# A change to a kernel

A Trainium2 kernel in Tile. Each change is traced through the code before it is run; then its result is given, and at the end why.

## The inputs

From the reference program:

~~~python
D_MODEL = 2048
BATCH = 1
SEQ = 256
DEPTH = 1
CHUNK = 64
D_MIX = D_MODEL
NORM_EPS = 1e-6
DSA_WIDTH = D_MIX // 2
DSA_HEAD_DIM = 128
DSA_HEADS = DSA_WIDTH // DSA_HEAD_DIM
IDX_HEADS = 16
IDX_DIM = 64
TOPK_MAX = 256
ROPE_THETA = 10000.0
RWKV_WIDTH = D_MIX - DSA_WIDTH
RWKV_HEAD_DIM = 64
RWKV_HEADS = RWKV_WIDTH // RWKV_HEAD_DIM
DECAY_LORA = 64
AICL_LORA = 64
GATE_LORA = 160
GN_EPS = 64e-5
N_GROUPS = 4
EXPERTS_PER_GROUP = 4
N_EXPERTS = N_GROUPS * EXPERTS_PER_GROUP
TOP_K_IN_GROUP = 2
D_EXPERT = 512
DSA_SPLITS = (DSA_WIDTH, DSA_WIDTH, DSA_WIDTH, IDX_HEADS * IDX_DIM, IDX_DIM, IDX_HEADS)
RWKV_SPLITS = (RWKV_WIDTH, DECAY_LORA, RWKV_WIDTH, RWKV_WIDTH, AICL_LORA, GATE_LORA)
DSA_COLS = sum(DSA_SPLITS)
RWKV_COLS = sum(RWKV_SPLITS)
IN_COLS = DSA_COLS + RWKV_COLS
DEPTH_2 = 2
HEAD_DIM = 128
EPS = 1e-6
DN_QK_HEADS = 8
DN_V_HEADS = 16
DN_DK = 128
DN_DV = 128
DN_CONV = 4
DN_CHUNK = 64
SW_HEADS = 8
SW_PATTERNS = ((128, 1), (512, 4), (2048, 16))
def setup_inputs(seed=0):
    out = dict(first_inputs(seed))
    for name, value in second_inputs(seed + 1).items():
        if name != "x":
            out[name + "_2"] = value
    return out
def setup_inputs(seed=0):
    import zlib
    import numpy as np
    out = dict(_drawn_inputs(seed))
    spreads = {}
    factors = {'q_gain': 4.986,
     'k_gain': 6.255,
     'k_k': 21.787,
     'ln_x_w': 12.994,
     'ln_x_b': 27.634,
     'b_route_group': 8.0,
     'b_route_expert': 23.059,
     'g_ffn': 4.313,
     'dn_norm_w_2': 23.272,
     'norm_w_2': 2.985}
    for name, (base, spread) in spreads.items():
        noise = np.random.default_rng([zlib.crc32(name.encode()), seed]).standard_normal(out[name].shape)
        drawn = base * np.exp(spread * noise) if base else spread * noise
        out[name] = __import__('jax').numpy.asarray(drawn.astype(out[name].dtype))
    for name, factor in factors.items():
        out[name] = (out[name] * factor).astype(out[name].dtype)
    return out
~~~

## The kernel

This version passes the check below. Parts that the changes do not touch are left out, as marked.

~~~python
# ... lines 1 to 3 stand in the diff
import concourse.bass as bass
import concourse.tile as tile
from concourse import mybir
F = mybir.dt.float32
R = mybir.dt.float32r
I32 = mybir.dt.int32
U8 = mybir.dt.uint8
BF = mybir.dt.bfloat16
AF = mybir.ActivationFunctionType
OP = mybir.AluOpType
AX = mybir.AxisListType.X
S = 256
D = 2048
KD = D // 128
MAGIC = float(0x5F3759DF)
NEG = -1.0e30
TAKEN = -3.0e38
W_Q, W_K, W_V, W_QI, W_KI, W_WI = 0, 1024, 2048, 3072, 4096, 4160
W_R, W_DW, W_RK, W_RV, W_DA, W_DG = 4176, 5200, 5264, 6288, 7312, 7376
H_AQ, H_AK, H_AV, H_AZ, H_AB, H_AA = 0, 1024, 2048, 4096, 6144, 6160
H_BQ, H_BK, H_BV, H_BZ = 6176, 9248, 10272, 11296
MIX_TILES = ["da", "dg", "last"]
for _g in range(4):
    MIX_TILES += [("k", 2 * _g), ("k", 2 * _g + 1), ("v", 2 * _g), ("v", 2 * _g + 1),
                  ("r", 2 * _g), ("r", 2 * _g + 1)]
MIX_POS = {t: i for i, t in enumerate(MIX_TILES)}
HYB_TILES = []
# ... lines 31 to 34 left out
HYB_POS = {t: i for i, t in enumerate(HYB_TILES)}
SC_TILES = [(kind, i) for i in range(24) for kind in ("c", "u", "b", "z")]
SC_POS = {t: i for i, t in enumerate(SC_TILES)}
COLS = {}
_n = 0
for _name, _w in (("g_mix", 16), ("g_ffn", 16), ("norm0", 16), ("norm1", 16), ("mu", 27), ("w0", 8),
# ... lines 41 to 48 left out
    ROWS[_name] = (_n, _n + _w)
    _n += _w
N_ROWS = _n
CONST = {}
_n = 0
for _name, _w in (("ident", 128), ("ones", 128), ("incl", 128), ("strict", 128), ("iota", 128),
                  ("blk", 128), ("neg1u", 128), ("neg1l", 128), ("hsel", 8), ("wgt4", 4),
                  ("nsel", 16), ("up_dec", 128), ("lo_dec", 128)):
    CONST[_name] = (_n, _n + _w)
    _n += _w
N_CONST = _n
MASKS = {}
_n = 0
for _name, _w in [("rw", 512)] + [(f"u{b}", 128) for b in (2, 4, 8, 16, 32, 64)] + [("l32", 128)] + \
        [(f"l{b}", 128) for b in (2, 4, 8, 16)]:
    MASKS[_name] = (_n, _n + _w)
    _n += _w
N_MASKS = _n
class Net:
    def __init__(self, ctx, tc, A):
        self.ctx, self.tc, self.nc, self.A = ctx, tc, tc.nc, A
        nc = self.nc
        E = ctx.enter_context
        self.cp = E(tc.tile_pool(name="cp", bufs=1))
        self.hp = E(tc.tile_pool(name="hp", bufs=2))
        self.wp = E(tc.tile_pool(name="wp", bufs=4))
        self.sp = E(tc.tile_pool(name="sp", bufs=3))
# ... lines 76 to 81 stand in the diff
        return self.ps.tile([128, 512], F, name="bank", tag="bank")
    def c(self, name, p=128):
        a, b = CONST[name]
        return self.const[:p, a:b]
    def col(self, name, i=None, n=1):
        a, b = COLS[name]
        return self.cols[:, a:b] if i is None else self.cols[:, a + i:a + i + n]
    def row(self, name):
        a, b = ROWS[name]
        return self.rows[:, a:b]
    def mask(self, name):
        a, b = MASKS[name]
        return self.masks[:, a:b]
    def load_consts(self):
        nc, A = self.nc, self.A
        q = nc.gpsimd
        self.cols = self.cp.tile([128, N_COLS], F, name="cols")
        q.dma_start(self.cols, A["cols"])
        self.const = self.cp.tile([128, N_CONST], F, name="const")
        q.dma_start(self.const, A["const"])
        self.masks = self.cp.tile([128, N_MASKS], U8, name="masks")
        with self.tc.tile_pool(name="mk", bufs=1) as mk:
            m = mk.tile([128, N_MASKS], F, name="m")
            q.dma_start(m, A["masks"])
            q.tensor_copy(self.masks, m)
        self.rows = self.cp.tile([128, N_ROWS], F, name="rows")
        q.dma_start(self.rows, A["rows"].to_broadcast([128, N_ROWS]))
        self.ident = self.c("ident")
    def rsqrt(self, z, shape, tag, pool=None):
        nc = self.nc
        p, n = shape
        pool = pool or self.sm
        yi = pool.tile([p, n], I32, name="rq_i", tag=f"{tag}_i", bufs=1)
        t = pool.tile([p, n], F, name="rq_t", tag=f"{tag}_t", bufs=1)
        y = pool.tile([p, n], F, name="rq_y", tag=f"{tag}_y")
        nc.vector.tensor_scalar(yi, z.bitcast(I32), 1, None, op0=OP.logical_shift_right)
        nc.vector.tensor_scalar(yi, yi, -1.0, MAGIC, op0=OP.mult, op1=OP.add)
        y0 = yi.bitcast(F)
        for _ in range(3):
            nc.vector.tensor_tensor(out=t, in0=y0, in1=y0, op=OP.mult)
            nc.vector.scalar_tensor_tensor(t, t, -0.5, z, op0=OP.mult, op1=OP.mult)
            nc.vector.scalar_tensor_tensor(y, t, 1.5, y0, op0=OP.add, op1=OP.mult)
            y0 = y
        return y
    def transpose(self, out, in_):
        p = in_.shape[0]
        self.nc.tensor.transpose(out, in_, self.ident[:p, :p])
    def split(self, hi, lo, src, scale=None):
        nc = self.nc
        if scale is None:
            nc.scalar.activation(hi, src, AF.Copy)
            nc.vector.tensor_tensor(out=lo, in0=src, in1=hi.bitcast(F), op=OP.subtract)
        else:
            nc.scalar.activation(hi, src, AF.Copy, scale=scale)
            nc.vector.scalar_tensor_tensor(lo, src, scale, hi.bitcast(F), op0=OP.mult, op1=OP.subtract)
# ... lines 137 to 146 stand in the diff
        nc = self.nc
        ps = self.acc()[:m, :256]
        per = min(KD, 1024 // m)
        for k in range(KD):
            if k % per == 0:
                wh, wl = self.weights(src[:, k * m:(k + per) * m])
            s = slice(k % per * m, k % per * m + m)
            hh, hl = self.hT(k)
            nc.tensor.matmul(ps, wh[:, s], hh, start=(k == 0), stop=False)
            nc.tensor.matmul(ps, wh[:, s], hl, start=False, stop=False)
            nc.tensor.matmul(ps, wl[:, s], hh, start=False, stop=(k == KD - 1))
        return ps
    def project_ts(self, srcs, lhs):
        nc = self.nc
        out = [self.acc(), self.acc()]
        kn = 4 * srcs.shape[0]
        for k in range(kn):
            if k % 2 == 0:
                wh, wl = self.weights(srcs[k // 4, :, k % 4 * 512:k % 4 * 512 + 1024])
            s = slice(k % 2 * 512, k % 2 * 512 + 512)
            hh, hl = lhs(k)
            for t in range(2):
                ts = slice(t * 128, t * 128 + 128)
                nc.tensor.matmul(out[t], hh[:, ts], wh[:, s], start=(k == 0), stop=False)
                nc.tensor.matmul(out[t], hh[:, ts], wl[:, s], start=False, stop=False)
                nc.tensor.matmul(out[t], hl[:, ts], wh[:, s], start=False, stop=(k == kn - 1))
        return out
    def load_x(self):
        nc = self.nc
        xp = self.ctx.enter_context(self.tc.tile_pool(name="xp", bufs=1, side="right"))
# ... lines 177 to 179 left out
    def new_hT(self):
        hh = [self.hp.tile([128, 8, S], R, name="hh") for _ in range(2)]
        hl = [self.hp.tile([128, 8, S], R, name="hl") for _ in range(2)]
        self.hT_tiles = (hh, hl)
    def hT(self, k):
        hh, hl = self.hT_tiles
        return hh[k // 8][:, k % 8], hl[k // 8][:, k % 8]
    def start_norm(self):
        self.ssq = self.sm.tile([128, 2, 4], F, name="ssq")
    def norm_chunk(self, j, gain):
        nc = self.nc
        for t in range(2):
            junk = self.sm.tile([128, 512], BF, name="junk", bufs=1)
            nc.scalar.activation(junk, self.x[:, t, j * 512:j * 512 + 512], AF.Square,
                                 accum_out=self.ssq[:, t, j:j + 1])
        if gain is None:
            return
        for kk in range(0, 4, 2):
            pt = self.bank().rearrange("p (a b) -> p a b", a=2)
            for i in range(2):
                k = 4 * j + kk + i
                for t in range(2):
                    self.transpose(pt[:, i, t * 128:t * 128 + 128], self.x[:, t, k * 128:k * 128 + 128])
            for i in range(2):
                k = 4 * j + kk + i
                hh, hl = self.hT(k)
                self.split(hh, hl, pt[:, i], scale=self.col(gain, k))
    def end_norm(self, parts=4):
        nc = self.nc
        z = self.sm.tile([128, 2], F, name="z")
        nc.vector.tensor_reduce(out=z, in_=self.ssq[:, :, :parts], axis=AX, op=OP.add)
        nc.vector.tensor_scalar(z, z, 1.0 / D, 1e-6, op0=OP.mult, op1=OP.add)
        self.rstd = self.rsqrt(z, (128, 2), "rstd")
    def rstd_rows(self):
        nc = self.nc
        ps = self.bank()
        dg = self.sm.tile([128, 2, 128], F, name="dg", bufs=1)
        for t in range(2):
            nc.vector.tensor_scalar(dg[:, t], self.ident, self.rstd[:, t:t + 1], None, op0=OP.mult)
            nc.tensor.matmul(ps[:, t * 128:t * 128 + 128], self.c("ones"), dg[:, t], start=True, stop=True)
        self.rbc = self.sm.tile([128, S], F, name="rbc", bufs=1)
        nc.scalar.activation(self.rbc, ps[:, :S], AF.Copy)
    def from_x(self, gain):
        self.new_hT()
        self.start_norm()
        for j in range(4):
            self.norm_chunk(j, gain)
        self.end_norm()
    def add_out(self, chunks, lhs, gain, last):
        nc = self.nc
        for j in range(4):
# ... lines 231 to 234 left out
            if last:
                self.norm_chunk(j, gain)
    def tri_inverse(self, a4, form, pool):
# ... lines 238 to 240 left out
        first, second = (u4, t4) if form == "C" else (t4, u4)
# ... lines 242 to 244 left out
        nc.vector.tensor_tensor(out=first, in0=a4, in1=bc(neg), op=OP.mult)
        nc.vector.tensor_tensor(out=first, in0=first, in1=bc(self.ident), op=OP.add)
        nc.vector.transpose(out=flat(second), in_=flat(first))
        for b in (2, 4, 8, 16, 32, 64):
            hp = self.bank().rearrange("p (a b) -> p a b", a=4)
            for i in range(4):
                nc.tensor.matmul(hp[:, i], a4[:, i], t4[:, i] if form == "C" else u4[:, i],
                                 start=True, stop=True)
            hn = pool.tile([128, 4, 128], F, name="thn")
            nc.scalar.activation(hn, hp, AF.Copy, scale=-1.0)
# ... lines 255 to 270 left out
            elif b == 32:
                nc.vector.copy_predicated(t4, bc(self.mask("l32")), tp)
        return u4
    def rwkv_consts(self):
        nc, A = self.nc, self.A
        rp = self.rp
        self.mu1 = rp.tile([128, 27], F, name="mu1", bufs=1)
        nc.vector.tensor_scalar(self.mu1, self.col("mu"), -1.0, 1.0, op0=OP.mult, op1=OP.add)
        half = rp.tile([128, 24], F, name="halves", bufs=1)
        for i, n in enumerate(("w0", "a0", "k_a")):
            nc.vector.tensor_scalar(half[:, 8 * i:8 * i + 8], self.col(n), 0.5, None, op0=OP.mult)
# ... lines 282 to 287 left out
        for i in range(2):
            g = rp.tile([128, 4, 4, 128], F, name=f"G{i}", bufs=1)
            nc.gpsimd.memset(g, 0.0)
            self.G.append(g)
        self.g_next = 0
        self.st = []
        for i in range(2):
            t = rp.tile([128, 128], F, name=f"st{i}", bufs=1)
            nc.gpsimd.memset(t, 0.0)
            self.st.append(t)
    def shifted(self, tile_key, out, pad_tag="pad"):
        nc = self.nc
        i = MIX_POS[tile_key]
        ps = self.project_ws(self.A["w_mix"][i])
        pad = self.rp.tile([128, 257], F, name="pad", tag=pad_tag)
        nc.gpsimd.memset(pad[:, 0:1], 0.0)
        nc.vector.tensor_tensor(out=pad[:, 1:], in0=ps, in1=self.rbc, op=OP.mult)
        nc.scalar.activation(out, pad[:, 1:], AF.Copy, scale=self.mu1[:, i:i + 1])
        nc.vector.scalar_tensor_tensor(out, pad[:, :256], self.col("mu", i), out, op0=OP.mult, op1=OP.add)
        return out
    def rwkv_lora(self):
# ... lines 309 to 311 left out
        nc.scalar.activation(self.th[:64], self.th[:64], AF.Tanh)
        self.sg = []
        for n in ("dg", "last"):
            d = self.shifted(n, t("t_" + n))
            if n == "last":
                self.dsa_keys(d)
            nc.scalar.activation(d, d, AF.Tanh, scale=0.5)
            nc.vector.tensor_scalar(d, d, 0.5, 0.5, op0=OP.mult, op1=OP.add)
            self.sg.append(d)
# ... lines 321 to 327 left out
    def rwkv_group(self, g, kvr):
# ... lines 329 to 333 left out
        for i in range(2):
            sq = work("sq")
            nc.scalar.activation(sq, kvr["k", i], AF.Square, scale=self.col("k_k", 2 * g + i))
            nc.tensor.matmul(ss, self.c("hsel")[:, 4 * i:4 * i + 4], sq, start=(i == 0), stop=(i == 1))
# ... lines 338 to 342 left out
        for i in range(2):
# ... lines 344 to 347 left out
            gates.append(up)
# ... lines 349 to 351 left out
            nc.vector.scalar_tensor_tensor(kk, kf, self.col("k_k", p), bank[:, :S], op0=OP.mult, op1=OP.mult)
            ta, tw = work("ta"), work("tw")
            for o, rows, b in ((ta, slice(64, 128), self.a0h), (tw, slice(0, 64), self.w0h)):
                bank = self.bank()
                nc.tensor.matmul(bank[:, :S], up[rows, 0], self.th[rows], start=True, stop=True)
                nc.scalar.activation(o, bank[:, :S], AF.Tanh, scale=0.5, bias=b[:, p:p + 1])
# ... lines 358 to 369 left out
            for h in range(2):
                nc.scalar.activation(kr[:, 0, h], lp[:, h, :128], AF.Exp, bias=nlm[:, h])
                nc.scalar.activation(kr[:, 1, h], lp[:, h, 1:], AF.Exp, bias=nlm[:, h])
                nc.scalar.activation(kb[:, 0, h], lp[:, h, 1:], AF.Exp, bias=lp[:, h, 64:65], scale=-1.0)
# ... lines 374 to 382 left out
            nc.scalar.activation(kp, ta, AF.Identity, scale=self.kah[:, p:p + 1], bias=self.kac[:, p:p + 1])
# ... lines 384 to 386 left out
            nc.vector.scalar_tensor_tensor(rk, rf, self.col("r_k", p), kp, op0=OP.mult, op1=OP.mult)
# ... lines 388 to 391 left out
            bons.append(bon)
# ... lines 393 to 397 left out
            nc.scalar.activation(vk, bank.rearrange("p (a b) -> p a b", a=4), AF.Copy)
            G = self.G[self.g_next % 2]
            self.g_next += 1
            for ch in range(2):
                for h in range(2):
                    bank = self.bank()
                    hs = slice(64 * h, 64 * h + 64)
# ... lines 405 to 412 left out
            for ch in range(2):
# ... lines 414 to 416 left out
                for h in range(2):
                    hs = slice(64 * h, 64 * h + 64)
# ... lines 419 to 421 left out
                nc.scalar.activation(xs, bank[:, :128], AF.Copy, scale=-1.0)
                for h in range(2):
                    hs = slice(64 * h, 64 * h + 64)
# ... lines 425 to 431 left out
                for h in range(2):
                    hs = slice(64 * h, 64 * h + 64)
# ... lines 434 to 437 left out
                nc.scalar.activation(ytok[:, ch, 2 * i:2 * i + 2], yb[:, :128].rearrange("p (a b) -> p a b", a=2),
                                     AF.Copy)
                if ch == 0:
                    nc.tensor.matmul(yb[:, 128:256], vk[:, 2], vk[:, 0], start=True, stop=False)
                    nc.tensor.matmul(yb[:, 128:256], vk[:, 3], sa, start=False, stop=True)
                    for h in range(2):
                        hs = slice(64 * h, 64 * h + 64)
                        nc.scalar.activation(st[hs, hs], yb[hs, 128 + 64 * h:192 + 64 * h], AF.Copy, scale=ds[hs])
# ... lines 446 to 450 left out
        sq = tmp("ysq", (128, 8, 64), bufs=1)
        nc.scalar.activation(sq, y8, AF.Square)
        v = tmp("yv", (128, 8))
        nc.vector.tensor_reduce(out=v, in_=sq, axis=AX, op=OP.add)
# ... lines 455 to 458 left out
        for i in range(2):
# ... lines 460 to 465 left out
            nc.scalar.activation(y, bank[:, :S], AF.Identity, scale=self.col("ln_w", p), bias=self.col("ln_b", p))
# ... lines 467 to 471 left out
            self.split(yh[:, i], yl[:, i], y)
    def y_pair(self, pool):
        yh = pool.tile([128, 2, S], R, name="yh", bufs=self.y_bufs)
        yl = pool.tile([128, 2, S], R, name="yl", bufs=self.y_bufs)
        self.y_tiles.append((yh, yl))
# ... lines 477 to 480 left out
    def rope(self, dst, src, cos, sin, half, pool, tag):
        nc = self.nc
        n = src.shape[1]
        full = [128, n, 2 * half]
        b = pool.tile(full, F, name="rope_b", tag=tag)
# ... lines 486 to 504 left out
    def dsa_keys(self, kiwi):
# ... lines 506 to 508 left out
        bank = self.bank()
# ... lines 510 to 512 left out
        nc.scalar.activation(kt, bank[:, :S].rearrange("p (a b) -> p a b", a=2), AF.Copy)
# ... lines 514 to 516 left out
        bank = self.bank()
        for t in range(2):
            r = self.rti[:, t]
            self.rope(kd[:, t, 0:1], kt[:, t:t + 1, :64], r[:, :64], r[:, 64:], 32, dp, "rope_k")
            nc.scalar.activation(kd[:, t, 1], kd[:, t, 0], AF.Copy)
            self.transpose(bank[:, 128 * t:128 * t + 128], kd[:, t].rearrange("p a b -> p (a b)"))
        self.kiT = dp.tile([128, S], F, name="kiT")
        nc.scalar.activation(self.kiT, bank[:, :S], AF.Copy)
    def dsa_queries(self):
        nc, dp = self.nc, self.dp
        self.qiT = dp.tile([128, 8, S], F, name="qiT")
        for j in range(2):
            out = self.project_ts(self.A["w_dsa"][j], self.hT)
            for t in range(2):
                q = dp.tile([128, 8, 64], F, name="qa")
                nc.scalar.activation(q, out[t].rearrange("p (a b) -> p a b", a=8), AF.Copy, scale=self.rstd[:, t:t + 1])
# ... lines 533 to 538 left out
                nc.scalar.activation(self.qiT[:, 4 * j:4 * j + 4, 128 * t:128 * t + 128],
                                     bank.rearrange("p (a b) -> p a b", a=4), AF.Copy)
    def dsa_index(self):
        nc, dq = self.nc, self.dq
        self.sel = dq.tile([128, 2, S], F, name="sel")
        for t in range(2):
            n = 128 * t + 128
            sc = dq.tile([128, S], F, name="sc", bufs=2)
            for h in range(0, 16, 4):
                for i in range(2):
                    hs = slice(64 * i, 64 * i + 64)
# ... lines 550 to 564 left out
            for _ in range(8):
                nc.vector.max(m8, sc[:, :n])
                nc.vector.match_replace(sc[:, :n], m8, sc[:, :n], TAKEN)
            nc.vector.tensor_scalar(self.sel[:, t, :n], sc[:, :n], 0.9 * TAKEN, NEG, op0=OP.is_gt, op1=OP.mult)
    def dsa_values(self):
        nc = self.nc
        self.vt = self.dq.tile([128, 2, 1024], F, name="vt")
        for j in range(2):
            out = self.project_ts(self.A["w_dsa"][2 + j], self.hT)
            for t in range(2):
                nc.scalar.activation(self.vt[:, t, 512 * j:512 * j + 512], out[t], AF.Copy, scale=self.rstd[:, t:t + 1])
    def dsa_heads(self, i, j):
# ... lines 577 to 581 left out
        for t in range(2):
# ... lines 583 to 598 left out
            nc.scalar.activation(res[:, :, 128 * t:128 * t + 128], bank.rearrange("p (a b) -> p a b", a=4), AF.Copy)
# ... lines 600 to 612 left out
    def dsa_attend(self, j, qT, kT):
        nc, dq = self.nc, self.dq
        for h in range(0, 4, 2):
            po = self.bank().rearrange("p (a b) -> p a b", a=2)
            for t in range(2):
# ... lines 618 to 623 left out
                nc.vector.scalar_tensor_tensor(lg[:, :, :n], bank[:, :, :n], 128 ** -0.5,
                                               self.sel[:, t:t + 1, :n].to_broadcast([128, 2, n]),
# ... lines 626 to 634 left out
                nc.scalar.activation(pt[:, :, :t + 1], bank[:, :, :t + 1], AF.Copy)
# ... lines 636 to 641 left out
            self.split(yh, yl, po)
    def layer_mix(self):
        nc, A, pool = self.nc, self.A, self.tc.tile_pool
        self.new_hT()
        with pool(name="yp", bufs=4) as self.yp, pool(name="dp", bufs=1) as self.dp:
            with pool(name="xt", bufs=2) as xt:
                for q in range(4):
                    xT = xt.tile([128, 4, S], F, name="xT")
                    nc.scalar.dma_start(xT, A["xT"][:, 4 * q:4 * q + 4])
                    for kk in range(4):
                        k = 4 * q + kk
                        self.split(*self.hT(k), xT[:, kk], scale=self.col("g_mix", k))
                self.start_norm()
                for t in range(2):
                    x0 = xt.tile([128, D], F, name="x0")
                    nc.scalar.dma_start(x0, A["x"][:, t])
                    junk = xt.tile([128, D], BF, name="x0_sq", bufs=1)
                    nc.scalar.activation(junk, x0, AF.Square, accum_out=self.ssq[:, t, 0:1])
                self.end_norm(1)
# ... lines 661 to 670 left out
            with pool(name="dq", bufs=1) as self.dq:
# ... lines 672 to 679 left out
                self.new_hT()
                self.start_norm()
                self.add_out(wo[:, 0:2], lambda k: self.yT(8 + k), "g_ffn", True)
                self.end_norm()
    def route(self):
        nc, mp = self.nc, self.mp
        t_ = lambda n, shape, dt=F: mp.tile(list(shape), dt, name=n, bufs=1)
        wr = t_("wr", (128, KD * 20))
        nc.gpsimd.dma_start(wr, self.A["w_route"])
        wh, wl = t_("wrh", (128, KD * 20), R), t_("wrl", (128, KD * 20), R)
        self.split(wh, wl, wr)
        ps = self.bank()
        for k in range(KD):
            s = slice(20 * k, 20 * k + 20)
            hh, hl = self.hT(k)
            nc.tensor.matmul(ps[:20, :S], wh[:, s], hh, start=(k == 0), stop=False)
            nc.tensor.matmul(ps[:20, :S], wl[:, s], hh, start=False, stop=False)
            nc.tensor.matmul(ps[:20, :S], wh[:, s], hl, start=False, stop=(k == KD - 1))
        lt = t_("lt", (20, S))
        nc.scalar.activation(lt, ps[:20, :S], AF.Copy)
        lg = t_("rlg", (128, 2, 20))
        bank = self.bank()
# ... lines 702 to 707 left out
        def first_max(e, mx, out):
            m = t_(out + "_m", (128, 2, 1))
            o = t_(out, (128, 2, 4))
            nc.vector.tensor_tensor(out=o, in0=e, in1=bc4(mx), op=OP.is_equal)
            nc.vector.tensor_tensor(out=o, in0=o, in1=wgt, op=OP.mult)
            nc.vector.tensor_reduce(out=m, in_=o, axis=AX, op=OP.max)
            nc.vector.tensor_tensor(out=o, in0=o, in1=bc4(m), op=OP.is_equal)
# ... lines 715 to 727 left out
        self.oh = first_max(eg, reduced(eg, OP.max, "egm"), "oh")
        den = reduced(eg, OP.add, "den")
        le4 = t_("le4", (128, 2, 4, 4))
        nc.vector.tensor_tensor(out=le4, in0=lg[:, :, 4:].rearrange("p t (g e) -> p t e g", g=4),
                                in1=self.oh[:, :, None, :].to_broadcast([128, 2, 4, 4]), op=OP.mult)
        le = t_("le", (128, 2, 4))
        nc.vector.tensor_reduce(out=le, in_=le4, axis=AX, op=OP.add)
        ee = exps(le, "ee")
        o1 = first_max(ee, reduced(ee, OP.max, "eem"), "o1")
        e2 = t_("e2", (128, 2, 4))
        nc.vector.scalar_tensor_tensor(e2, o1, -2.0, ee, op0=OP.mult, op1=OP.add)
        m2 = reduced(e2, OP.max, "m2")
        o2 = first_max(e2, m2, "o2")
        nc.vector.scalar_tensor_tensor(den, m2, 1.0, den, op0=OP.add, op1=OP.mult)
        nc.vector.reciprocal(den, den)
        nc.vector.tensor_tensor(out=o2, in0=o2, in1=bc4(m2), op=OP.mult)
        nc.vector.tensor_tensor(out=o1, in0=o1, in1=o2, op=OP.add)
        nc.vector.tensor_tensor(out=o1, in0=o1, in1=bc4(den), op=OP.mult)
        self.rc = t_("rc", (128, 2, 4, 6))
        for t in range(2):
            for g in range(4):
                nc.vector.tensor_scalar(self.rc[:, t, g, 0:4], o1[:, t], self.oh[:, t, g:g + 1], None, op0=OP.mult)
            nc.vector.tensor_copy(self.rc[:, t, :, 4:6], self.rstd[:, t:t + 1, None].to_broadcast([128, 4, 2]))
        bank = self.bank()
        nc.tensor.matmul(bank[:, 0:4], self.c("strict"), self.oh[:, 0], start=True, stop=True)
        nc.tensor.matmul(bank[:, 4:8], self.c("strict"), self.oh[:, 1], start=True, stop=False)
        nc.tensor.matmul(bank[:, 4:8], self.c("ones"), self.oh[:, 0], start=False, stop=True)
        nc.tensor.matmul(bank[:, 8:12], self.c("ones"), self.oh[:, 0], start=True, stop=False)
        nc.tensor.matmul(bank[:, 8:12], self.c("ones"), self.oh[:, 1], start=False, stop=True)
        pl = t_("pl", (128, 2, 4))
        nc.vector.tensor_tensor(out=pl, in0=bank[:, :8].rearrange("p (a b) -> p a b", a=2), in1=self.oh, op=OP.mult)
        self.rank = reduced(pl, OP.add, "rank")
        big = t_("big", (128, 1))
# ... lines 761 to 854 stand in the diff
        self.sel4 = t_("nsel4", (4, 512))
        nc.gpsimd.dma_start(self.sel4, A["sel4"][:, 256:768])
        self.qsc = t_("qsc", (4, 1))
        nc.gpsimd.dma_start(self.qsc, A["q_scale"])
        ps = self.project_ws(A["w_ab"], 32)
        ab = t_("ab", (32, S))
        nc.vector.tensor_tensor(out=ab, in0=ps, in1=self.rbc[:32], op=OP.mult)
        bank = self.bank()
        for t in range(2):
            self.transpose(bank[:, 32 * t:32 * t + 32], ab[:, 128 * t:128 * t + 128])
        bank = bank[:, :64].rearrange("p (a b) -> p a b", a=2)
        row = lambda n: self.row(n)[:, None, :].to_broadcast([128, 2, 16])
        self.beta = t_("beta", (128, 2, 16))
        nc.scalar.activation(self.beta, bank[:, :, 0:16], AF.Tanh, scale=0.5)
        nc.vector.tensor_scalar(self.beta, self.beta, 0.5, 0.5, op0=OP.mult, op1=OP.add)
        self.hbeta = t_("hbeta", (128, 2, 16))
        nc.vector.tensor_scalar(self.hbeta, self.beta, 0.5, None, op0=OP.mult)
        z, e = t_("az", (128, 2, 16)), t_("ae", (128, 2, 16))
        nc.vector.tensor_tensor(out=z, in0=bank[:, :, 16:32], in1=row("dt_bias"), op=OP.add)
        nc.vector.tensor_scalar(e, z, -1.0, None, op0=OP.mult)
        nc.vector.tensor_tensor(out=e, in0=e, in1=z, op=OP.min)
        nc.scalar.activation(e, e, AF.Exp)
        nc.scalar.activation(e, e, AF.Ln, bias=1.0)
        nc.vector.scalar_tensor_tensor(z, z, 0.0, e, op0=OP.max, op1=OP.add)
        al = t_("al", (128, 16))
        nc.scalar.activation(al, self.row("a_log"), AF.Exp)
        nc.vector.scalar_tensor_tensor(z, z, -1.0, al[:, None, :].to_broadcast([128, 2, 16]), op0=OP.mult, op1=OP.mult)
        bank = self.bank()
# ... lines 883 to 886 left out
        nc.scalar.activation(self.gc, bank[:, :32].rearrange("p (a b) -> p a b", a=2), AF.Copy)
# ... lines 888 to 894 left out
        bank = self.bank()
# ... lines 896 to 898 left out
        nc.scalar.activation(self.gcT, bank[:16, :S], AF.Copy)
        self.hdn = t_("hdn", (128, 1))
        nc.vector.tensor_scalar(self.hdn, self.col("dn_norm"), 0.5, None, op0=OP.mult)
    def conv_silu(self, key, col, out):
        nc, dn = self.nc, self.dn
        ps = self.project_ws(self.A["w_hyb"][HYB_POS[key]])
        pad = dn.tile([128, S + 3], F, name="cpad", tag="work", bufs=5)
        nc.gpsimd.memset(pad[:, 0:3], 0.0)
        nc.vector.tensor_tensor(out=pad[:, 3:], in0=ps, in1=self.rbc, op=OP.mult)
        w = lambda j: self.col("dn_conv", 4 * col + j)
        y = dn.tile([128, S], F, name="cy", tag="work", bufs=5)
        nc.scalar.activation(y, pad[:, 0:S], AF.Copy, scale=w(0))
# ... lines 911 to 913 left out
        nc.scalar.activation(th, y, AF.Tanh, scale=0.5)
        nc.vector.scalar_tensor_tensor(out, th, 1.0, y, op0=OP.add, op1=OP.mult)
    def silu2(self, key, out, pool):
        nc = self.nc
        ps = self.project_ws(self.A["w_hyb"][HYB_POS[key]])
        z = pool.tile([128, S], F, name="zz", tag="work", bufs=5)
        nc.vector.tensor_tensor(out=z, in0=ps, in1=self.rbc, op=OP.mult)
        nc.scalar.activation(out, z, AF.Tanh, scale=0.5)
# ... lines 922 to 935 left out
    def delta_group(self, g, qk, v, z):
# ... lines 937 to 940 left out
        for i in range(4):
            sq = tmp("nsq", (128, S), tag="work", bufs=5)
            nc.scalar.activation(sq, flat[:, i], AF.Square)
            nc.tensor.matmul(ss, self.c("nsel")[:, 4 * i:4 * i + 4], sq, start=(i == 0), stop=(i == 3))
# ... lines 945 to 952 left out
        for hq in range(2):
# ... lines 954 to 957 left out
            nc.scalar.activation(kt, bank[:, :128], AF.Copy)
            gram = tmp("gram", (128, 2, 2, 128), bufs=1)
            for ch in range(2):
                cs = slice(128 * ch, 128 * ch + 128)
# ... lines 962 to 964 left out
                nc.scalar.activation(gram[:, :, ch], bank[:, :S].rearrange("p (a b) -> p a b", a=2), AF.Copy)
# ... lines 966 to 968 left out
            for i in range(2):
                h = 2 * hq + i
                H = 4 * g + h
# ... lines 972 to 975 left out
                for ch in range(2):
                    gs = self.gc[:, ch, H:H + 1]
                    cs = slice(128 * ch, 128 * ch + 128)
# ... lines 979 to 983 left out
                nc.scalar.activation(d[:, 2:4], d[:, 2:4], AF.Exp, scale=-1.0)
# ... lines 985 to 991 left out
                for ch in range(2):
                    nc.scalar.activation(vb[:, 2 * i + ch], bank[:, 128 * ch:128 * ch + 128], AF.Copy,
                                         scale=self.hbeta[:, ch, H:H + 1])
            u4 = self.tri_inverse(a4, "B", dn)
            ot = tmp("ot", (128, 4, 128))
            for i in range(2):
                h = 2 * hq + i
                H = 4 * g + h
# ... lines 1000 to 1002 left out
                nc.scalar.activation(vn, bank[:, 0:128], AF.Copy)
# ... lines 1004 to 1007 left out
                nc.scalar.activation(st, bank[:, 128:256], AF.Copy)
# ... lines 1009 to 1012 left out
                nc.scalar.activation(ot[:, 2 * i], bank[:, 0:128], AF.Copy)
# ... lines 1014 to 1016 left out
                nc.scalar.activation(ot[:, 2 * i + 1], bank[:, 256:384], AF.Copy, scale=self.eg[:, 1, H:H + 1])
# ... lines 1018 to 1020 left out
                nc.scalar.activation(vn, bank[:, 0:128], AF.Copy)
                nc.tensor.matmul(bank[:, 128:256], qd[:, 2 * i + 1], vn, start=True, stop=True)
                nc.vector.tensor_tensor(out=ot[:, 2 * i + 1], in0=bank[:, 128:256], in1=ot[:, 2 * i + 1], op=OP.add)
            sq = tmp("osq", (128, 4, 128), tag="oy", bufs=1)
            nc.scalar.activation(sq, ot, AF.Square)
            m = tmp("om", (128, 4))
            nc.vector.tensor_reduce(out=m, in_=sq, axis=AX, op=OP.add)
# ... lines 1028 to 1037 left out
            self.split(yh, yl, y)
    def sw_rope(self, q, t):
# ... lines 1040 to 1043 left out
        self.nc.scalar.activation(q[:, :, :32], d, AF.Copy)
    def sw_heads(self, chunk, name):
# ... lines 1046 to 1048 left out
        for t in range(2):
            q = sw.tile([128, 4, 128], F, name="sq", bufs=1)
            nc.scalar.activation(q, out[t].rearrange("p (a b) -> p a b", a=4), AF.Copy, scale=self.rstd[:, t:t + 1])
# ... lines 1052 to 1055 left out
            nc.scalar.activation(res[:, :, 128 * t:128 * t + 128], bank.rearrange("p (a b) -> p a b", a=4), AF.Copy)
        return res
    def sw_values(self):
        nc = self.nc
        self.vt = self.sw.tile([128, 2, 1024], F, name="svt", bufs=1)
        for j in range(2):
            out = self.project_ts(self.A["w_sw"][2 + j], self.hT)
            for t in range(2):
                nc.scalar.activation(self.vt[:, t, 512 * j:512 * j + 512], out[t], AF.Copy, scale=self.rstd[:, t:t + 1])
    def sw_attend(self, h, qs, kT):
        nc, sw = self.nc, self.sw
        po = self.bank()[:, :S]
        for t in range(2):
# ... lines 1069 to 1093 left out
            nc.scalar.activation(pt[:, :n], bank[:, :n], AF.Copy)
# ... lines 1095 to 1102 left out
        self.split(yh[:, h % 2], yl[:, h % 2], y)
    def layer_hybrid(self):
        nc, A, pool = self.nc, self.A, self.tc.tile_pool
        self.rstd_rows()
        self.y_tiles, self.y_bufs = [], 8
        with pool(name="yp", bufs=8) as self.yp:
# ... lines 1109 to 1112 left out
            with pool(name="sw", bufs=2) as self.sw:
# ... lines 1114 to 1131 left out
                self.new_hT()
                self.start_norm()
                self.add_out(A["hyb_out"][:, 4:6], lambda k: self.yT(16 + k), "norm1", True)
                self.end_norm()
    def layer_conv(self):
        nc, A, pool = self.nc, self.A, self.tc.tile_pool
        self.rstd_rows()
        self.y_tiles, self.y_bufs = [], 12
        with pool(name="yp", bufs=12) as self.yp, pool(name="cv", bufs=2) as cv:
            tmp = lambda n, w=S: cv.tile([128, w], F, name=n)
            for i in range(24):
                ps = self.project_ws(A["w_sc"][SC_POS["c", i]])
                c = tmp("c")
                nc.vector.tensor_tensor(out=c, in0=ps, in1=self.rbc, op=OP.mult)
                ps = self.project_ws(A["w_sc"][SC_POS["u", i]])
                pad = tmp("upad", S + 2)
                nc.gpsimd.memset(pad[:, 0:2], 0.0)
                nc.vector.tensor_tensor(out=pad[:, 2:], in0=ps, in1=self.rbc, op=OP.mult)
                nc.vector.tensor_tensor(out=pad[:, 2:], in0=pad[:, 2:], in1=c, op=OP.mult)
                w = lambda j: self.col("sc_conv", 3 * i + j)
                y = tmp("y")
                nc.scalar.activation(y, pad[:, 0:S], AF.Copy, scale=w(0))
                for j in range(1, 3):
                    nc.vector.scalar_tensor_tensor(y, pad[:, j:j + S], w(j), y, op0=OP.mult, op1=OP.add)
                ps = self.project_ws(A["w_sc"][SC_POS["b", i]])
                b = tmp("b")
                nc.vector.tensor_tensor(out=b, in0=ps, in1=self.rbc, op=OP.mult)
                nc.vector.tensor_tensor(out=y, in0=y, in1=b, op=OP.mult)
                ps = self.project_ws(A["w_sc"][SC_POS["z", i]])
                z, th = tmp("z"), tmp("th")
                nc.vector.tensor_tensor(out=z, in0=ps, in1=self.rbc, op=OP.mult)
                nc.scalar.activation(th, z, AF.Tanh, scale=0.5)
                nc.vector.scalar_tensor_tensor(z, th, 1.0, z, op0=OP.add, op1=OP.mult)
                nc.vector.scalar_tensor_tensor(y, y, 0.5, z, op0=OP.mult, op1=OP.mult)
                if i % 2 == 0:
                    self.y_pair(self.yp)
                yh, yl = self.y_tiles[-1]
                self.split(yh[:, i % 2], yl[:, i % 2], y)
            fw = cv.tile([128, D], F, name="fw", bufs=1)
            nc.gpsimd.dma_start(fw, A["final_w"].to_broadcast([128, D]))
            self.start_norm()
            self.add_out(A["sc_out"], self.yT, None, True)
            self.end_norm()
            for j in range(4):
                for t in range(2):
                    cs = slice(512 * j, 512 * j + 512)
                    xs = self.x[:, t, cs]
                    nc.vector.scalar_tensor_tensor(xs, xs, self.rstd[:, t:t + 1], fw[:, cs], op0=OP.mult, op1=OP.mult)
                    nc.sync.dma_start(A["out"][:, t, cs], xs)
def program(ctx, tc, A):
    net = Net(ctx, tc, A)
# ... lines 1183 to 1189 stand in the diff
    k = w.shape[0] // 128
    out = np.empty((len(cols), 128, k, m), np.float32)
    v = w.reshape(k, 128, w.shape[1])
    for i, runs in enumerate(cols):
        at = 0
        for c, n in runs:
            out[i, :, :, at:at + n] = v[:, :, c:c + n].transpose(1, 0, 2)
            at += n
        out[i, :, :, at:] = 0
    return out.reshape(len(cols), 128, k * m)
def _ts(w, starts, n=512):
    k = w.shape[0] // 512
    v = w.reshape(k, 4, 128, w.shape[1])
    out = np.empty((len(starts), k, 128, 4, n), np.float32)
    for i, c in enumerate(starts):
        runs = [(c, n)] if isinstance(c, int) else c
        at = 0
        for c0, m in runs:
            out[i, :, :, :, at:at + m] = v[:, :, :, c0:c0 + m].transpose(0, 2, 1, 3)
            at += m
    return out.reshape(len(starts), k, 128, 4 * n)
def _feat(v):
    return v.reshape(-1, 128).T
def layouts(I):
    o = {}
    x = I["x"][0]
    o["x"] = x.reshape(2, 128, D).transpose(1, 0, 2)
    o["xT"] = x.T.reshape(KD, 128, S).transpose(1, 0, 2)
# ... lines 1218 to 1222 left out
    for t in MIX_TILES:
        if t == "da":
            r = [(W_DW, 64), (W_DA, 64)]
        elif t == "dg":
            r = [(W_DG, 128)]
        elif t == "last":
# ... lines 1229 to 1231 left out
        runs.append(r)
# ... lines 1233 to 1238 left out
        mus.append(m)
    k = w.reshape(KD, 128, -1)
    o["w_mix"] = _ws(w, [[(c, n) for c, n in r if c is not None] for r in runs])
    i = MIX_POS["last"]
    last = np.zeros((128, KD, 128), np.float32)
    last[:, :, 0:80] = k[:, :, W_KI:W_KI + 80].transpose(1, 0, 2)
    last[:, :, 96:128] = k[:, :, W_DG + 128:W_DG + 160].transpose(1, 0, 2)
    o["w_mix"][i] = last.reshape(128, -1)
# ... lines 1247 to 1251 left out
    gu = I["w_gate_lora_up"][0].reshape(160, 8, 128)
    lu[:, :, 1] = gu[:128]
    lu[96:, :, 2] = gu[128:]
    o["lora_up"] = lu.transpose(1, 0, 2, 3)
    wr = np.concatenate([I["w_route_group"][0], I["w_route_expert"][0]], 1)
    o["w_route"] = wr.reshape(KD, 128, 20).transpose(1, 0, 2).reshape(128, KD * 20)
    for n in ("w_e_gate", "w_e_up"):
        o[n] = I[n][0].reshape(16, 4, 4, 128, 512).transpose(0, 1, 3, 2, 4).reshape(16, 4, 128, 2048)
    o["w_e_down"] = I["w_e_down"][0].reshape(16, 4, 128, 4, 512).transpose(0, 3, 2, 1, 4).reshape(16, 4, 128, 2048)
# ... lines 1261 to 1277 left out
    put("g_ffn", _feat(I["g_ffn"][0]))
    put("norm0", _feat(I["norm_w_2"][0]))
# ... lines 1280 to 1299 left out
def constants():
# ... lines 1301 to 1309 left out
    put("iota", i[None, :])
# ... lines 1311 to 1346 left out
def kernel(**inputs):
    import concourse.bacc as bacc
    from concourse.bass_utils import run_bass_kernel_spmd
    arrays = layouts({n: np.asarray(v) for n, v in inputs.items()})
    nc = bacc.Bacc("TRN2", target_bir_lowering=False, num_devices=1)
    A = {n: nc.dram_tensor(n, a.shape, mybir.dt.from_np(a.dtype), kind="ExternalInput").ap()
         for n, a in arrays.items()}
    A["out"] = nc.dram_tensor("out", (128, 2, D), F, kind="ExternalOutput").ap()
# ... lines 1355 to 1358 left out
~~~

## The check

Each version is built for the chip and then run in the instruction-level simulator with its race detector on. The run must end, and the outputs must be finite and agree with the reference within bounds. A version can fail by a data race, a semaphore race, a deadlock, NaN or inf, wrong values, a read of memory that it has not written, or a refusal by the build. The simulator fills memory that was never written with NaN and refuses most reads of bytes that still belong to an earlier tile. Tile gives a tile its slot at its first write; tiles of one tag take their slots in the order in which the code first writes them, while other ready work may be reordered; a deadlock over slots is found when the kernel is built.

## Change 1, to the kernel above

~~~diff
--- before.py
+++ after.py
@@ -1,3 +1,4 @@
+import itertools
 import math
 from contextlib import ExitStack
 import numpy as np
@@ -76,6 +77,7 @@
         self.sm = E(tc.tile_pool(name="sm", bufs=2))
         self.ps = E(tc.tile_pool(name="ps", bufs=4, space=bass.MemoryType.PSUM))
         self.pa = E(tc.tile_pool(name="pa", bufs=4, space=bass.MemoryType.PSUM))
+        self.ring = itertools.repeat((self.wp, self.sp))
     def acc(self):
         return self.pa.tile([128, 512], F, name="acc", tag="acc")
     def bank(self):
@@ -137,10 +139,11 @@
     def weights(self, src):
         nc = self.nc
         n = src.shape[1]
-        w = self.wp.tile([128, 1024], F, name="w")
+        wp, sp = next(self.ring)
+        w = wp.tile([128, 1024], F, name="w")
         nc.sync.dma_start(w[:, :n], src)
-        wh = self.sp.tile([128, 1024], R, name="wh")
-        wl = self.sp.tile([128, 1024], R, name="wl")
+        wh = sp.tile([128, 1024], R, name="wh")
+        wl = sp.tile([128, 1024], R, name="wl")
         self.split(wh[:, :n], wl[:, :n], w[:, :n])
         return wh, wl
     def project_ws(self, src, m=128):
@@ -761,94 +764,115 @@
         nc.vector.tensor_reduce(out=big, in_=bank[:, 8:12], axis=AX, op=OP.max)
         self.full = t_("full", (128, 1), I32)
         nc.vector.tensor_scalar(self.full, big, 128.5, None, op0=OP.is_gt)
-    def experts(self, base):
+    def gather(self, g, rank):
+        nc, mp = self.nc, self.mp
+        sel = mp.tile([128, 2, 128], F, name="sel_g")
+        for t in range(2):
+            nc.vector.tensor_scalar(sel[:, t], self.c("iota"), rank[:, t], self.oh[:, t, g:g + 1],
+                                    op0=OP.is_equal, op1=OP.mult)
+        gh = self.hp.tile([128, KD, 128], R, name="gh", tag="hh")
+        gl = self.hp.tile([128, KD, 128], R, name="gl", tag="hl")
+        for k in range(0, KD, 4):
+            bank = self.bank().rearrange("p (a b) -> p a b", a=4)
+            for i in range(4):
+                for t in range(2):
+                    nc.tensor.matmul(bank[:, i], self.x[:, t, 128 * (k + i):128 * (k + i) + 128], sel[:, t],
+                                     start=(t == 0), stop=(t == 1))
+            for i in range(4):
+                self.split(gh[:, k + i], gl[:, k + i], bank[:, i], scale=self.col("g_ffn", k + i))
+        bank = self.bank()
+        for t in range(2):
+            nc.tensor.matmul(bank[:, 0:6], sel[:, t], self.rc[:, t, g], start=(t == 0), stop=(t == 1))
+        for t in range(2):
+            self.transpose(bank[:, 128 + 128 * t:256 + 128 * t], sel[:, t])
+        rg = mp.tile([128, 6], F, name="rg")
+        nc.vector.tensor_copy(rg, bank[:, 0:6])
+        selT = mp.tile([128, 2, 128], R, name="selT")
+        nc.scalar.activation(selT, bank[:, 128:384].rearrange("p (a b) -> p a b", a=2), AF.Copy)
+        rh = mp.tile([128, 1], F, name="rh")
+        nc.vector.tensor_scalar(rh, rg[:, 4:5], 0.5, None, op0=OP.mult)
+        cw = mp.tile([128, 4], F, name="cw")
+        nc.vector.tensor_scalar(cw, rg[:, 0:4], rg[:, 4:5], rh, op0=OP.mult, op1=OP.mult)
+        return gh, gl, selT, rh, cw
+    def expert(self, g, e, gathered, down):
         nc, mp, A = self.nc, self.mp, self.A
+        gh, gl, _, rh, cw = gathered
+        x = 4 * g + e
+        gu = []
+        for n in ("w_e_gate", "w_e_up"):
+            ps = self.bank()
+            for k in range(KD):
+                if k % 2 == 0:
+                    wh, wl = self.weights(A[n][x, k // 4, :, k % 4 * 512:k % 4 * 512 + 1024])
+                s = slice(k % 2 * 512, k % 2 * 512 + 512)
+                nc.tensor.matmul(ps, gh[:, k], wh[:, s], start=(k == 0), stop=False)
+                nc.tensor.matmul(ps, gh[:, k], wl[:, s], start=False, stop=False)
+                nc.tensor.matmul(ps, gl[:, k], wh[:, s], start=False, stop=(k == KD - 1))
+            gu.append(ps)
+        he = mp.tile([128, 512], F, name="he")
+        nc.scalar.activation(he, gu[0], AF.Tanh, scale=rh)
+        nc.vector.scalar_tensor_tensor(he, he, 1.0, gu[0], op0=OP.add, op1=OP.mult)
+        nc.vector.scalar_tensor_tensor(he, gu[1], cw[:, e:e + 1], he, op0=OP.mult, op1=OP.mult)
+        bank = self.bank()
+        for i in range(4):
+            self.transpose(bank[:, 128 * i:128 * i + 128], he[:, 128 * i:128 * i + 128])
+        hh = mp.tile([128, 512], R, name="heh")
+        hl = mp.tile([128, 512], R, name="hel")
+        self.split(hh, hl, bank)
+        for j in range(4):
+            for k in range(4):
+                if k % 2 == 0:
+                    wh, wl = self.weights(A["w_e_down"][x, j, :, k * 512:k * 512 + 1024])
+                s = slice(k % 2 * 512, k % 2 * 512 + 512)
+                ks = slice(128 * k, 128 * k + 128)
+                first, last = e == 0 and k == 0, e == 3 and k == 3
+                nc.tensor.matmul(down[j], hh[:, ks], wh[:, s], start=first, stop=False)
+                nc.tensor.matmul(down[j], hh[:, ks], wl[:, s], start=False, stop=False)
+                nc.tensor.matmul(down[j], hl[:, ks], wh[:, s], start=False, stop=last)
+    def experts(self, base, gain):
+        nc, mp = self.nc, self.mp
         rank = self.rank
         if base:
             rank = mp.tile([128, 2, 1], F, name="rank_b", bufs=1)
             nc.vector.tensor_scalar(rank, self.rank, -float(base), None, op0=OP.add)
+        nxt = self.gather(0, rank)
         for g in range(4):
-            sel = mp.tile([128, 2, 128], F, name="sel_g")
-            for t in range(2):
-                nc.vector.tensor_scalar(sel[:, t], self.c("iota"), rank[:, t], self.oh[:, t, g:g + 1],
-                                        op0=OP.is_equal, op1=OP.mult)
-            gh = self.hp.tile([128, KD, 128], R, name="gh", tag="hh")
-            gl = self.hp.tile([128, KD, 128], R, name="gl", tag="hl")
-            for k in range(0, KD, 4):
-                bank = self.bank().rearrange("p (a b) -> p a b", a=4)
-                for i in range(4):
-                    for t in range(2):
-                        nc.tensor.matmul(bank[:, i], self.x[:, t, 128 * (k + i):128 * (k + i) + 128], sel[:, t],
-                                         start=(t == 0), stop=(t == 1))
-                for i in range(4):
-                    self.split(gh[:, k + i], gl[:, k + i], bank[:, i], scale=self.col("g_ffn", k + i))
-            bank = self.bank()
-            for t in range(2):
-                nc.tensor.matmul(bank[:, 0:6], sel[:, t], self.rc[:, t, g], start=(t == 0), stop=(t == 1))
-            for t in range(2):
-                self.transpose(bank[:, 128 + 128 * t:256 + 128 * t], sel[:, t])
-            rg = mp.tile([128, 6], F, name="rg")
-            nc.vector.tensor_copy(rg, bank[:, 0:6])
-            selT = mp.tile([128, 2, 128], R, name="selT")
-            nc.scalar.activation(selT, bank[:, 128:384].rearrange("p (a b) -> p a b", a=2), AF.Copy)
-            rh = mp.tile([128, 1], F, name="rh")
-            nc.vector.tensor_scalar(rh, rg[:, 4:5], 0.5, None, op0=OP.mult)
-            cw = mp.tile([128, 4], F, name="cw")
-            nc.vector.tensor_scalar(cw, rg[:, 0:4], rg[:, 4:5], rh, op0=OP.mult, op1=OP.mult)
+            gathered = nxt
             down = [self.acc() for _ in range(4)]
             for e in range(4):
-                x = 4 * g + e
-                gu = []
-                for n in ("w_e_gate", "w_e_up"):
-                    ps = self.bank()
-                    for k in range(KD):
-                        if k % 2 == 0:
-                            wh, wl = self.weights(A[n][x, k // 4, :, k % 4 * 512:k % 4 * 512 + 1024])
-                        s = slice(k % 2 * 512, k % 2 * 512 + 512)
-                        nc.tensor.matmul(ps, gh[:, k], wh[:, s], start=(k == 0), stop=False)
-                        nc.tensor.matmul(ps, gh[:, k], wl[:, s], start=False, stop=False)
-                        nc.tensor.matmul(ps, gl[:, k], wh[:, s], start=False, stop=(k == KD - 1))
-                    gu.append(ps)
-                he = mp.tile([128, 512], F, name="he")
-                nc.scalar.activation(he, gu[0], AF.Tanh, scale=rh)
-                nc.vector.scalar_tensor_tensor(he, he, 1.0, gu[0], op0=OP.add, op1=OP.mult)
-                nc.vector.scalar_tensor_tensor(he, gu[1], cw[:, e:e + 1], he, op0=OP.mult, op1=OP.mult)
-                bank = self.bank()
-                for i in range(4):
-                    self.transpose(bank[:, 128 * i:128 * i + 128], he[:, 128 * i:128 * i + 128])
-                hh = mp.tile([128, 512], R, name="heh")
-                hl = mp.tile([128, 512], R, name="hel")
-                self.split(hh, hl, bank)
-                for j in range(4):
-                    for k in range(4):
-                        if k % 2 == 0:
-                            wh, wl = self.weights(A["w_e_down"][x, j, :, k * 512:k * 512 + 1024])
-                        s = slice(k % 2 * 512, k % 2 * 512 + 512)
-                        ks = slice(128 * k, 128 * k + 128)
-                        first, last = e == 0 and k == 0, e == 3 and k == 3
-                        nc.tensor.matmul(down[j], hh[:, ks], wh[:, s], start=first, stop=False)
-                        nc.tensor.matmul(down[j], hh[:, ks], wl[:, s], start=False, stop=False)
-                        nc.tensor.matmul(down[j], hl[:, ks], wh[:, s], start=False, stop=last)
+                if e == 2 and g < 3:
+                    nxt = self.gather(g + 1, rank)
+                self.expert(g, e, gathered, down)
+            if g == 3:
+                self.new_hT()
+                if not base:
+                    self.start_norm()
             for j in range(4):
                 dh = mp.tile([128, 512], R, name="dh")
                 dl = mp.tile([128, 512], R, name="dl")
                 self.split(dh, dl, down[j])
                 for t in range(2):
                     bank = self.bank()
-                    nc.tensor.matmul(bank, selT[:, t], dh, start=True, stop=False)
-                    nc.tensor.matmul(bank, selT[:, t], dl, start=False, stop=True)
+                    nc.tensor.matmul(bank, gathered[2][:, t], dh, start=True, stop=False)
+                    nc.tensor.matmul(bank, gathered[2][:, t], dl, start=False, stop=True)
                     xs = self.x[:, t, 512 * j:512 * j + 512]
                     nc.vector.tensor_tensor(out=xs, in0=bank, in1=xs, op=OP.add)
+                if g == 3:
+                    self.norm_chunk(j, gain)
     def layer_moe(self):
         nc, tc = self.nc, self.tc
-        with tc.tile_pool(name="mp", bufs=2) as self.mp:
+        ring = self.ring
+        with tc.tile_pool(name="mp", bufs=2) as self.mp, tc.tile_pool(name="wq", bufs=12) as wq, \
+                tc.tile_pool(name="sq", bufs=2) as sq:
+            self.ring = zip(itertools.cycle([self.wp] * 4 + [wq] * 12), itertools.cycle([self.sp] * 3 + [sq] * 2))
             self.route()
-            x0 = self.x
-            self.experts(0)
+            self.experts(0, "norm0")
             full = nc.values_load(self.full[0:1, 0:1], min_val=0, max_val=1,
                                   skip_runtime_bounds_check_because="a comparison gives 0 or 1")
             with tc.If(full > 0):
-                self.experts(128)
+                self.experts(128, "norm0")
+        self.ring = ring
+        self.end_norm()
     def delta_consts(self):
         nc, dn, A = self.nc, self.dn, self.A
         t_ = lambda n, shape: dn.tile(list(shape), F, name=n, bufs=1)
@@ -1183,7 +1207,6 @@
     net.load_consts()
     net.layer_mix()
     net.layer_moe()
-    net.from_x("norm0")
     net.layer_hybrid()
     net.layer_conv()
 def _ws(w, cols, m=128):
~~~

### Trace

1. Hunks in order.
- `import itertools` is added.
- `self.ring = itertools.repeat((self.wp, self.sp))` is added.
- `weights` takes its two pools from `next(self.ring)`; tags "w", "wh", "wl".
- `experts` is divided into `gather`, `expert` and `experts(base, gain)`. Gather g+1 is written before expert 2 of group g. At `g == 3` the code calls `new_hT` (tags "hh", "hl"), `start_norm` in the first pass only, and `norm_chunk` after each j.
- `layer_moe` opens `wq` (12 slots) and `sq` (2 slots), sets a cycling ring, calls `experts` once outside and once inside `tc.If(full > 0)`, restores the ring and calls `end_norm`.
- `net.from_x("norm0")` is removed.

2. Ring. `repeat` gives the same pair for ever, so other layers are unchanged. In the MoE layer the first member runs wp four times then wq twelve times; the second runs sp three times then sq twice. One pass makes 4·4·(8+8+8) = 384 calls. Call 0 takes (wp, sp), call 3 (wp, sq), call 4 (wq, sq), call 5 (wq, sp), call 16 (wp, sp). Each weight tile is consumed by the matmuls of its own two k steps before the next is written, so a slot never waits on work written later. Both cycles are infinite, so `next` cannot run out. No deadlock arises here.

3. Space per partition. wq adds 12·4 KiB = 48 KiB; sq adds 2 tags·2·4 = 16 KiB. Others: hp 32, wp 16, sp 24, x 16, mp about 30, const 5.1, masks 1.9, sm a little over 3. That makes about 192 KiB, plus `cols` and `rows`, whose widths are partly in left-out lines. The Trainium skill's page on SBUF gives about 208 KiB usable. The total cannot be formed exactly; nothing printed shows an overflow.

4. Early gather: does reading `self.x` before group g's update change values? `gather(g + 1)` runs before `xs` receives group g's sum. `self.oh` is the one-hot of `first_max`, so a token belongs to one group. `selT` has zero columns for other tokens, so the update adds zero to rows of group g+1. The selected x rows are equal before and after. Tile orders the later x write behind the gather's reads. `rc` holds the `rstd` taken in `route`, before any change. Values hold.

5. Lifetimes of gathered tiles. "hh" has two slots. gh0 and gh1 coexist from g=0, e=2. gh2 is first written at g=1, e=2, after every reader of gh0. gh3 waits for gh1 likewise. `selT`, `cw` and `rh` have bufs=2 in mp: group g and g+1 are live, and g+2 is written only after the last use of g. `gathered[2]` is selT, matching `return gh, gl, selT, rh, cw`. This closes on the code order.

6. PSUM. `down` takes the four acc slots. In `expert`, `gu` holds two banks, then one for the transposes. The gather falls before expert 2's banks and its own are drained by `split`, `tensor_copy` and the copy to selT. In the last group each bank is read by the x add, then `norm_chunk` takes two in turn, each with two transposed k blocks. Four slots suffice. Accumulation starts in one `down` bank stay as before: `first` at e=0, k=0.

7. `norm_chunk(j, gain)` for g=3: both t halves of chunk j have been added by then, and transposes read columns 512j to 512j+511. No later group changes them in the pass. `hT(4j..4j+3)` goes to hh[0] for j=0,1 and hh[1] for j=2,3. hh[0] takes the slot without gh3, hh[1] the other; gh3's readers have all been written. First pass is sound.

8. `ssq`: `start_norm` is called only with base 0, so both passes write the same tile, each with `accum_out` into every [t, j]. If the branch is skipped, the first pass's sums remain, and `end_norm` after the branch reads that tile. If taken, all eight entries are rewritten. Does `accum_out` overwrite? The passing code never clears `ssq` and memory starts as NaN, so an adding form would have given NaN there. This path is sound on both branches.

9. Does `hT` have the same property? `self.new_hT()` stands outside `if not base`. It assigns `self.hT_tiles = (hh, hl)` with new tiles. The Python of the `If` body is always traced, so after `layer_moe` `hT_tiles` names the second pass's tiles. Their only writer is `norm_chunk` in `experts(128, "norm0")`, inside `tc.If(full > 0)`. `layer_hybrid` then reads `self.hT(k)` in `project_ws` outside the branch. Formerly `from_x` ran after the branch unconditionally and wrote its own tiles.

10. When is the branch skipped? `full` is `big > 128.5`, big the largest group's token count. With 256 tokens over 4 groups the mean is 64, so skipping is the usual case. The drawn biases, with `b_route_group` scaled by 8.0, are not printed, so the actual count is not settled. If the branch is taken, steps 5 to 8 hold and the tiles are written.

11. In the skipped case, what is in those bytes? Each pass first-writes six "hh" tiles: gh0 to gh3, hh[0], hh[1]. With strict alternation over two slots, six is even, so pass 2's hh[0] lies where pass 1's hh[0] lay, and the bytes would hold the right first-pass values. That needs gh0' to take hh[0]'s slot. The first-pass `hT` tiles have no reader after their own `split`, so both slots may be free when gh0' is written, and no printed line fixes which is picked; the other pick swaps the halves and gives wrong values. Even on the lucky pick, the reading tile was never written on this path, and the bytes belong to the earlier first-pass tile; the check says most such reads are refused.

12. Engines of new accesses: `norm_chunk` and `split` use ScalarE and VectorE on PSUM, weights go by sync DMA to SBUF, and GpSimd touches no PSUM. One PSUM tensor input per VectorE instruction: `gu[1]` with `he` in SBUF, bank with `xs`. These are legal.

13. Weighing. The one open fault is step 9: `hT` after the branch names tiles written only under `full > 0`. If no group exceeds 128 tokens, the first hybrid projection reads tiles whose bytes are still another tile's. Wrong values from swapped halves rank second. A pass needs either an overflowing group or a coincidence of slots that the simulator accepts. The forecast is a refused read, with substantial doubt.

Verdict before the run: it reads memory that it has not written, or goes out of bounds (chance of passing: 40 in 100).

### Result

The version read memory that it had not written, or went out of bounds.

~~~text
RuntimeError: Attempt to read data for sbuf tensor hh_17546 (id: 3546) accessed memory that's potentially conflicting with
  - hh_12043 (line 184, 
~~~

## Trying a fix

Steps 9 and 11 found this. The tile read, hh_17546, is likely the second pass's, traced under `tc.If(full > 0)`; hh_12043, created at `new_hT`'s line 184, is likely the first pass's. The text is cut there. Both outcomes need one written set of hT tiles, with the second pass's gathers kept off its slots.

~~~diff
--- before.py
+++ after.py
@@ -771,6 +771,6 @@
             nc.vector.tensor_scalar(sel[:, t], self.c("iota"), rank[:, t], self.oh[:, t, g:g + 1],
                                     op0=OP.is_equal, op1=OP.mult)
-        gh = self.hp.tile([128, KD, 128], R, name="gh", tag="hh")
-        gl = self.hp.tile([128, KD, 128], R, name="gl", tag="hl")
+        gh = self.gp.tile([128, KD, 128], R, name="gh", tag="hh")
+        gl = self.gp.tile([128, KD, 128], R, name="gl", tag="hl")
         for k in range(0, KD, 4):
             bank = self.bank().rearrange("p (a b) -> p a b", a=4)
@@ -844,8 +844,7 @@
                     nxt = self.gather(g + 1, rank)
                 self.expert(g, e, gathered, down)
-            if g == 3:
+            if g == 3 and not base:
                 self.new_hT()
-                if not base:
-                    self.start_norm()
+                self.start_norm()
             for j in range(4):
                 dh = mp.tile([128, 512], R, name="dh")
@@ -863,13 +862,17 @@
         nc, tc = self.nc, self.tc
         ring = self.ring
-        with tc.tile_pool(name="mp", bufs=2) as self.mp, tc.tile_pool(name="wq", bufs=12) as wq, \
-                tc.tile_pool(name="sq", bufs=2) as sq:
-            self.ring = zip(itertools.cycle([self.wp] * 4 + [wq] * 12), itertools.cycle([self.sp] * 3 + [sq] * 2))
-            self.route()
-            self.experts(0, "norm0")
-            full = nc.values_load(self.full[0:1, 0:1], min_val=0, max_val=1,
-                                  skip_runtime_bounds_check_because="a comparison gives 0 or 1")
-            with tc.If(full > 0):
-                self.experts(128, "norm0")
+        with tc.tile_pool(name="mp", bufs=2) as self.mp:
+            self.gp = self.hp
+            with tc.tile_pool(name="wq", bufs=12) as wq, tc.tile_pool(name="sq", bufs=2) as sq:
+                self.ring = zip(itertools.cycle([self.wp] * 4 + [wq] * 12), itertools.cycle([self.sp] * 3 + [sq] * 2))
+                self.route()
+                self.experts(0, "norm0")
+            with tc.tile_pool(name="gp", bufs=2) as self.gp, tc.tile_pool(name="wb", bufs=4) as wb, \
+                    tc.tile_pool(name="sb", bufs=2) as sb:
+                self.ring = zip(itertools.cycle([self.wp] * 4 + [wb] * 4), itertools.cycle([self.sp] * 3 + [sb] * 2))
+                full = nc.values_load(self.full[0:1, 0:1], min_val=0, max_val=1,
+                                      skip_runtime_bounds_check_because="a comparison gives 0 or 1")
+                with tc.If(full > 0):
+                    self.experts(128, "norm0")
         self.ring = ring
         self.end_norm()
~~~

The first pass writes both halves of the hT tiles outside the branch, and a taken branch rewrites the same tiles, so the hybrid layer reads written bytes either way. Second-pass gathers use `gp`, so none waits for an hT slot that is freed only after the branch. `gp` 32 KiB, `wb` 16 and `sb` 16 equal the 64 KiB of the closed `wq` and `sq`. The new risk is reusing those bytes across the branch; it looks small. Chance of passing: 85 in 100.

The patched version passed the check.

The run confirms that the hT read after the branch is now of written bytes; the patched version was not run on a chip. A branch that was likely skipped leaves `gp`, `wb` and `sb` built but not exercised. The patch cures the fault and gives up extra weight slots in the second pass, four instead of twelve. "Both outcomes need one written set" is too strong: tiles made and written after the branch would also serve.

## Why change 1 failed

The rule, from the check: most reads are refused where the bytes belong to another tile, so a tile read after a runtime branch needs a writer on each path. The change put the only writer of the hT tiles that `layer_hybrid` reads under `tc.If(full > 0)`. In the original kernel, the unconditional `net.from_x("norm0")` after the branch made and wrote its own tiles.

On a chip (not run) it depends on slots: if each second-pass tile took its counterpart's slot, the bytes hold the right values; otherwise halves are swapped. No printed line settles which.

The trace in hindsight. Step 9 decided it. Step 7 states as fact that `hh[0]` takes the slot without gh3. Its first write needs `down[0]`, and so every read of gh3, to be finished, so both slots may be free then and no printed line fixes the pick; the first pass is sound either way. The recounts hold: 4·4·(8+8+8) = 384 weight calls per pass, 48 KiB for `wq`, 16 KiB for `sq`, six `hh` tiles per pass. Step 10 left open whether the branch runs; the refused read points to a skip, since a taken branch would have written the tile. Step 11's choice of slot remains open, as does step 3's total, which rests on left-out widths. The swapped halves of step 11 cannot arise in the patched version, whose branch makes no new `hT` tiles.

To carry over. When a computation moves inside code that is also traced under a runtime `tc.If`, check every Python attribute rebound there: any tile read after the branch needs a writer on the skipped path as well.
